# A change to a kernel

A Trainium2 kernel in Tile. Each change is traced through the code before it is run; then its result is given, and at the end why.

## The inputs

From the reference program:

~~~python
D_MODEL = 1024
BATCH = 1
SEQ = 256
DEPTH = 2
N_BRANCH = 4
W_BRANCH = 256
NORM_EPS = 1e-6
S5_GROUP = 16
S5_GROUPS = W_BRANCH // S5_GROUP
S5_STATE = 64
ATT_HEADS = 4
ATT_DIM = W_BRANCH // ATT_HEADS
IDX_HEADS = 4
IDX_DIM = 32
TOPK_MAX = 256
Q_BLOCK = 128
ROPE_THETA = 10000.0
RG_BLOCKS = 4
RG_BDIM = W_BRANCH // RG_BLOCKS
RG_C = 8.0
CONV_WIDTH = 4
RW_HEADS = 4
RW_DIM = W_BRANCH // RW_HEADS
RW_DECAY_LORA = 32
RW_A_LORA = 32
RW_GATE_LORA = 64
RW_GN_EPS = 64e-5
RW_WIDTHS = (W_BRANCH, W_BRANCH, W_BRANCH, RW_DECAY_LORA, RW_A_LORA, RW_GATE_LORA)
RW_COLS = 3 * W_BRANCH + RW_DECAY_LORA + RW_A_LORA + RW_GATE_LORA
IN_WIDTHS = (W_BRANCH,
             W_BRANCH, W_BRANCH, W_BRANCH,
             IDX_HEADS * IDX_DIM, IDX_DIM, IDX_HEADS,
             W_BRANCH, W_BRANCH,
             RW_COLS)
D_IN = 6 * W_BRANCH + IDX_HEADS * IDX_DIM + IDX_DIM + IDX_HEADS + RW_COLS
N_EXPERTS = 16
N_GROUPS = 4
EXP_PER_GROUP = N_EXPERTS // N_GROUPS
TOP_K = 2
~~~

The reference program's inputs, by name, type and shape:

~~~text
x: float32 [1, 256, 1024]
c: float32 [1, 1024]
positions: int32 [1, 256]
ada_w: float32 [2, 1024, 6144]
ada_b: float32 [2, 6144]
mix_norm_g: float32 [2, 1024]
w_in: float32 [2, 1024, 2596]
gate_w: float32 [2, 1024, 4096]
gate_b: float32 [2, 4096]
branch_w: float32 [2, 4, 256, 1024]
out_w: float32 [2, 1024, 1024]
s5_lam_re: float32 [2, 16, 64]
s5_lam_im: float32 [2, 16, 64]
s5_log_step: float32 [2, 16]
s5_b_re: float32 [2, 16, 64, 16]
s5_b_im: float32 [2, 16, 64, 16]
s5_c_re: float32 [2, 16, 16, 64]
s5_c_im: float32 [2, 16, 16, 64]
s5_d: float32 [2, 256]
s5_glu_w: float32 [2, 256, 256]
s5_glu_b: float32 [2, 256]
rg_conv_w: float32 [2, 4, 256]
rg_conv_b: float32 [2, 256]
rg_wr: float32 [2, 4, 64, 64]
rg_br: float32 [2, 4, 64]
rg_wi: float32 [2, 4, 64, 64]
rg_bi: float32 [2, 4, 64]
rg_lam: float32 [2, 256]
rw_mu: float32 [2, 896]
rw_w0: float32 [2, 256]
rw_w_up: float32 [2, 32, 256]
rw_a0: float32 [2, 256]
rw_a_up: float32 [2, 32, 256]
rw_g_up: float32 [2, 64, 256]
rw_k_k: float32 [2, 256]
rw_k_a: float32 [2, 256]
rw_r_k: float32 [2, 4, 64]
rw_gn_w: float32 [2, 256]
rw_gn_b: float32 [2, 256]
ffn_norm_g: float32 [2, 1024]
router_w: float32 [1024, 16]
router_b: float32 [16]
exp_w1: float32 [2, 16, 1024, 512]
exp_w3: float32 [2, 16, 1024, 512]
exp_w2: float32 [2, 16, 512, 1024]
final_norm_g: float32 [1024]
~~~

## The kernel

This version passes the check below. Parts that the changes do not touch are left out, as marked.

~~~python
import math
from contextlib import ExitStack
import numpy as np
import concourse.bass as bass
import concourse.tile as tile
from concourse import mybir
from concourse.bass import ds
F32 = mybir.dt.float32
BF16 = mybir.dt.bfloat16
I32 = mybir.dt.int32
F32R = mybir.dt.float32r
AF = mybir.ActivationFunctionType
OP = mybir.AluOpType
AX = mybir.AxisListType
ET = mybir.EngineType
P = 128
L, D, T = 2, 1024, 256
W = 256
KT = D // P
NE, NPAIR, DE = 16, 8, 512
# ... lines 21 to 27 stand in the diff
PSB = dict(acc=3, mx=2, rw=3)
TM = (164, 256, 256, 256)
ROUND = 12582912.0
BIG, TINY = 1.0e30, 2.0 ** -126
MASKED = -3.0e38
TAKEN = -3.4e38
COLS = [("mix_g", 8), ("ffn_g", 8), ("gate_b", 32), ("lam_re", 8), ("lam_im", 8), ("log_step", 8),
# ... lines 35 to 50 left out
def emit(tc, I, out):
    with ExitStack() as ctx:
        _emit(ctx, tc, I, out)
def flat(ap):
    n = len(ap.shape)
    if n == 2:
        return ap
    names = " ".join("abcd"[: n - 1])
    return ap.rearrange(f"p {names} -> p ({names})")
def bc(ap, shape):
    return ap.to_broadcast(list(shape))
class Pages:
    def __init__(self, pool, name, n):
        self.tiles = [pool.tile([P, 2048], F32, tag=f"{name}{i}", name=f"{name}{i}") for i in range(n)]
        self.free_pages = list(range(n))
        self.slots = []
        self.used = {}
        self.owner = {}
    def page(self):
        i = self.free_pages.pop(0)
        return i
    def take(self, shape, dt=F32):
        n = 1
        for d in shape[1:]:
            n *= d
        k = (n + 511) // 512
        if k > 2:
            i = self.page()
            raw, own = self.tiles[i][:, 0:n], (i, None)
        else:
            got = None
            if k == 1:
                if not self.slots:
                    i = self.page()
                    self.used[i] = 0
                    self.slots += [(i, j) for j in range(4)]
                got = self.slots.pop(0)
            else:
                for q in self.slots:
                    if q[1] % 2 == 0 and (q[0], q[1] + 1) in self.slots:
                        got = q
                        self.slots.remove(q)
                        self.slots.remove((q[0], q[1] + 1))
                        break
                if got is None:
                    i = self.page()
                    self.used[i] = 0
                    self.slots += [(i, j) for j in range(2, 4)]
                    got = (i, 0)
            i, j = got
            self.used[i] += k
            raw, own = self.tiles[i][:, 512 * j:512 * j + n], (i, (j, k))
        if dt != F32:
            raw = raw.bitcast(dt)
            assert raw.shape[1] == n
        ap = raw
        if len(shape) > 2:
            names = "abcde"[: len(shape) - 1]
            ap = raw.rearrange(f"p ({' '.join(names)}) -> p {' '.join(names)}", **dict(zip(names, shape[1:])))
        self.owner[id(ap)] = (ap, own)
        return ap
    def free(self, *aps):
        for ap in aps:
            _, (i, s) = self.owner.pop(id(ap))
            if s is None:
# ... lines 116 to 119 left out
            self.used[i] -= k
            if not self.used[i]:
                self.slots = [q for q in self.slots if q[0] != i]
                self.free_pages.append(i)
def _emit(ctx, tc, I, out):
    nc = tc.nc
    V, S, G, PE = nc.vector, nc.scalar, nc.gpsimd, nc.tensor
    const = ctx.enter_context(tc.tile_pool(name="const", bufs=1))
    small = ctx.enter_context(tc.tile_pool(name="small", bufs=2))
    psp = ctx.enter_context(tc.tile_pool(name="psp", bufs=1, space=bass.MemoryType.PSUM))
    hH, hL = (const.tile([P, 2048], F32R, tag=n, name=n) for n in ("h_hi", "h_lo"))
    R = Pages(const, "ring", NR)
    M = Pages(const, "page", NM)
    uid = [0]
    def ct(name, shape, dt=F32):
        return const.tile(list(shape), dt, tag=name, name=name)
    def sm(tag, shape, dt=F32, bufs=2):
        uid[0] += 1
        return small.tile(list(shape), dt, tag=tag, name=f"{tag}_{uid[0]}", bufs=bufs)
    def wt(tag):
        uid[0] += 1
        return small.tile([P, 1024], F32R, tag=tag, name=f"{tag}_{uid[0]}", bufs=NW)
    def pt(tag, shape):
# ... lines 143 to 149 stand in the diff
        plan, k, ng, seen = [], 0, len(groups), [0] * 4
        for c in PLAN:
            if c.isdigit():
                plan += adas[k:k + ng] + [("gate", l, seen[int(c)], int(c))]
                k += ng
                seen[int(c)] += 1
            else:
                plan.append(("br", l, "abcd".index(c)))
        return plan
    for kt in range(KT):
        order.append((("ada", 0, 0, kt), I["ada_w"][0, 0, kt], 2048))
        if kt == XAT:
            order.append((("x",), I["x"].rearrange("(a p) d -> p a d", p=P), None))
    for l in range(L):
# ... lines 164 to 167 left out
        for b, n in enumerate(TM):
            order.append((("tm", l, b), I["w_tm"][l, b], KT * n))
        for b in range(3):
            order.append((("fm", l, b), I["w_fm"][l, b], 2048))
        for key in fill_plan(l):
            order.append((key, I[{"br": "branch"}.get(key[0], key[0]) + "_w"][key[1:]], 2048))
        for k2 in range(4):
            order.append((("out", l, k2), I["out_w"][l, k2], 2048))
        for pr in range(NPAIR + 1):
            if pr < NPAIR:
                order.extend((("w13", l, pr, kt), I["w13"][l, pr, kt], 2048) for kt in range(KT))
            if pr:
                order.extend((("w2", l, pr - 1, ft), I["w2"][l, pr - 1, ft], 2048) for ft in range(4))
    def issue():
        key, src, n = order[state["next"]]
        if n is None:
            state["next"] += 1
            t = M.take(list(src.shape))
            nc.sync.dma_start(t, src)
            loaded[key] = (t, M)
            return True
        pages = R if R.free_pages else M if state["wide"] and len(M.free_pages) > state["keep"] else None
        if pages is None:
            return False
        state["next"] += 1
        t = pages.take([P, 2048])
        nc.sync.dma_start(t[:, :n], src[:, :n])
        loaded[key] = (t, pages)
        return True
# ... lines 197 to 203 stand in the diff
    def get(key):
        if key not in loaded:
            ahead()
        return loaded[key][0]
    def done(*keys):
        for key in keys:
            t, pages = loaded.pop(key)
            pages.free(t)
        ahead()
# ... lines 213 to 218 stand in the diff
    for l in range(L):
        c = ct(f"cols{l}", [P, NCOL])
        nc.scalar.dma_start(c, I["cols"][l])
        cols.append(c)
    def col(l, name, i=0, n=1):
        o = COL[name][0] + i
        return cols[l][:, o:o + n]
    pos_i = ct("pos_i", [P, 2], I32)
    nc.scalar.dma_start(pos_i, I["pos"])
    freq = ct("freq", [P, 48])
    nc.scalar.dma_start(freq, row("freq", 48))
    rtb = ct("rtb", [P, NE])
    nc.scalar.dma_start(rtb, row("router_b", NE))
    rtw = ct("rtw", [P, KT, NE])
    nc.scalar.dma_start(rtw, I["router_w"])
    rel = M.take([P, P])
    G.iota(rel, pattern=[[1, P]], base=0, channel_multiplier=-1, allow_small_or_imprecise_dtypes=True)
    identr = ct("identr", [P, P], F32R)
    V.tensor_scalar(identr, rel, 0.0, None, op0=OP.is_equal)
    ident = identr.bitcast(F32)
    before = ct("before", [P, P], BF16)
    V.tensor_scalar(before, rel, 0.0, None, op0=OP.is_gt)
    M.free(rel)
    ones_b = ct("ones_b", [P, P], BF16)
    V.memset(ones_b, 1.0)
    blk1 = ct("blk1", [P, P])
# ... lines 245 to 247 left out
    slots, t = ct("slots", [P, 2 * P], BF16), M.take([P, 2 * P])
    G.iota(t, pattern=[[1, 2 * P]], base=0, channel_multiplier=0, allow_small_or_imprecise_dtypes=True)
# ... lines 250 to 252 left out
    G.iota(ti, pattern=[[1, 64]], base=0, channel_multiplier=0)
    for j in range(2):
        G.iota(si[64 * j:64 * j + 64], pattern=[[0, 64]], base=0, channel_multiplier=1)
    m2 = ct("m2", [P, 2, 64])
    V.tensor_tensor(m2[:, 0], ti, si, OP.is_gt)
    V.tensor_tensor(m2[:, 1], ti, si, OP.is_ge)
    eye = ct("eye", [P, 64])
    V.tensor_tensor(eye, ti, si, OP.is_equal)
    V.tensor_tensor(si, ti, si, OP.bitwise_xor)
    lev = ct("lev", [P, 6, 64], BF16)
    for k in range(6):
        V.tensor_scalar(ti, si, k, None, op0=OP.logical_shift_right)
        V.scalar_tensor_tensor(lev[:, k], ti, 1.0, m2[:, 0], op0=OP.is_equal, op1=OP.mult)
    M.free(si, ti)
    code16 = ct("code16", [P, NE])
    G.iota(code16, pattern=[[-1, NE]], base=NE, channel_multiplier=0, allow_small_or_imprecise_dtypes=True)
    ebase = ct("ebase", [P, NE])
    for e0, b_ in ((0, 32), (8, 96)):
        G.iota(ebase[:, e0:e0 + 8], pattern=[[P, 8]], base=b_, channel_multiplier=0, allow_small_or_imprecise_dtypes=True)
    tie = ct("tie", [P, 4, 4])
# ... lines 273 to 276 left out
    cw_c = ct("cw_c", [P, 1])
# ... lines 278 to 281 left out
        V.tensor_scalar(i, a.bitcast(I32), 1, None, op0=OP.logical_shift_right)
# ... lines 283 to 290 left out
    def rsqrt1(o, a, tag):
        i, t, h = sm(tag + "i", [P, 1], I32), sm(tag + "t", [P, 1]), sm(tag + "h", [P, 1])
        V.tensor_scalar(i, a.bitcast(I32), 1, None, op0=OP.logical_shift_right)
        V.tensor_scalar(h, a, -0.5, None, op0=OP.mult)
        V.tensor_scalar(i, i, -1.0, float(0x5F3759DF), op0=OP.mult, op1=OP.add)
        y = i.bitcast(F32)
        for k in range(3):
            V.tensor_scalar(t, y, y, h, op0=OP.mult, op1=OP.mult)
            nx = o if k == 2 else sm(tag + f"y{k}", [P, 1])
            V.scalar_tensor_tensor(nx, t, 1.5, y, op0=OP.add, op1=OP.mult)
            y = nx
    def mean_square(t, s0, s1, u):
        V.tensor_scalar(u, s0, 1.0 / D, 1e-6, op0=OP.mult, op1=OP.add)
        V.scalar_tensor_tensor(t, s1, 1.0 / D, u, op0=OP.mult, op1=OP.add)
# ... lines 305 to 332 left out
        V.tensor_scalar(q, q, 1.0, None, op0=OP.add)
# ... lines 334 to 369 left out
        V.tensor_scalar(p, p, 1.0, None, op0=OP.add)
        V.tensor_scalar(n, n, 127.0, 8388608.0, op0=OP.add, op1=OP.mult)
# ... lines 372 to 374 left out
    def log1p_twice(o, q, t, s):
        V.tensor_scalar(o, q, 2.0, None, op0=OP.add)
        V.reciprocal(o, o)
        V.tensor_tensor(o, o, q, OP.mult)
        V.tensor_tensor(t, o, o, OP.mult)
        V.tensor_scalar(s, t, 4.0 / 17, 4.0 / 15, op0=OP.mult, op1=OP.add)
        for c in (13, 11, 9, 7, 5, 3):
            V.tensor_tensor(s, s, t, OP.mult)
            V.tensor_scalar(s, s, 4.0 / c, None, op0=OP.add)
# ... lines 384 to 395 stand in the diff
    G.memset(ones_f, 1.0)
    def ada(l, g, kt):
        early = (l, g) in EARLY
        if kt == 0:
            b = M.take([P, 512])
            G.memset(b, 0.0)
            nc.scalar.dma_start(b[0:P:32, :], I["ada_b"][l, g])
            part[l, g] = b, pt("acc", [P, 512]) if early else M.take([P, 2048])
        b, p = part[l, g]
        w = get(("ada", l, g, kt))
        if early:
            for j in range(4):
                PE.matmul(p[32 * j:32 * j + 32, :], csil[:, kt, :], w[:, 512 * j:512 * j + 512],
                          start=kt == 0, stop=kt == KT - 1)
        else:
            for j in range(4):
                js = slice(512 * j, 512 * j + 512)
                if kt == 0:
                    S.activation(p[:, js], w[:, js], AF.Copy, scale=csil[:, kt, 0:1])
                else:
                    V.scalar_tensor_tensor(p[:, js], w[:, js], csil[:, kt, 0:1], p[:, js], op0=OP.mult, op1=OP.add)
        done(("ada", l, g, kt))
        if kt == KT - 1:
            if not early:
                a, p = p, pt("acc", [P, 512])
# ... lines 421 to 432 left out
    def ada_rows(o, r, j0):
        for j in range(2):
            p = pt("mx", [P, 512])
            q = slice(32 * (j0 + j), 32 * (j0 + j) + 1)
            PE.matmul(p, ones_f[q, :], r[q, :], start=True, stop=True)
            S.activation(o[:, 512 * j:512 * j + 512], p, AF.Copy, scale=0.5)
    def mod_values(l, g, r):
        o = ada_cols(r)
        if g < 2:
            sh = sm(f"shift{g}", [P, KT])
            V.tensor_copy(sh, flat(o[:, 2 * g:2 * g + 2, :]))
            mod[l, "shift", g] = sh
        if g != 1:
            sc = sm(f"scale{g}", [P, KT])
            j = 2 if g == 0 else 0
            V.scalar_tensor_tensor(sc, flat(o[:, j:j + 2, :]), 1.0, col(l, "mix_g" if g == 0 else "ffn_g", 0, 8),
                                   op0=OP.add, op1=OP.mult)
            mod[l, "scale", g // 2] = sc
# ... lines 451 to 454 left out
        if g == 2:
            rs, t = sm("rtws", [P, KT, NE], F32, 1), M.take([P, KT, NE])
            V.tensor_tensor(rs, rtw, bc(mod[l, "scale", 1][:, :, None], [P, KT, NE]), OP.mult)
            V.tensor_tensor(t, rtw, bc(mod[l, "shift", 1][:, :, None], [P, KT, NE]), OP.mult)
            p = pt("mx", [P, NE])
            for kt in range(KT):
                PE.matmul(p, ones_f, t[:, kt], start=kt == 0, stop=kt == KT - 1)
# ... lines 462 to 464 left out
            mod[l, "router"] = rs, rb
    def gate_rows(l, i):
        r = mod[l, "rows", i]
        o = M.take([P, 2, 512])
        ada_rows(flat(o), r, 2 * i)
        M.free(r)
        return flat(o), o
    def squares(ss, x, a, f):
        q = M.take([P, 512])
        S.activation(q, x[:, a, 512 * f:512 * f + 512], AF.Square, accum_out=ss[a][:, f:f + 1])
        M.free(q)
    def rstd(ss, a):
        t, r, u = sm(f"ss1{a}", [P, 1]), sm(f"rstd{a}", [P, 1]), sm(f"ss0{a}", [P, 1])
        mean_square(t, ss[a][:, 0:1], ss[a][:, 1:2], u)
        rsqrt1(r, t, f"rs{a}")
        return r
    def square_sums():
        return [sm(f"ss{a}", [P, 2]) for a in range(2)]
    def norms(x):
        ss = square_sums()
        for a in range(2):
            for f in range(2):
                squares(ss, x, a, f)
        return [rstd(ss, a) for a in range(2)]
    def modT(x, rs, sc, sh, put):
        def one(kt, o, p):
            if kt % 2:
                S.activation(o, p, AF.Identity, scale=sc[:, kt:kt + 1], bias=sh[:, kt:kt + 1])
# ... lines 493 to 495 left out
        for a in range(2):
            S.activation(xh[a][0], x[:, a, 0:512], AF.Copy, scale=rs[a])
            V.tensor_scalar(xh[a][1], x[:, a, 512:D], rs[a], None, op0=OP.mult)
        for k2 in range(KT // 2):
# ... lines 500 to 507 left out
    def halves(hi, lo, a):
        S.activation(hi, a, AF.Copy)
        V.tensor_tensor(lo, a, hi.bitcast(F32), OP.subtract)
    def modT_halves(x, rs, sc, sh):
        def put(k2, p, one):
# ... lines 513 to 515 left out
            halves(hH[:, 512 * k2:512 * k2 + 512], hL[:, 512 * k2:512 * k2 + 512], flat(t))
            M.free(t)
        modT(x, rs, sc, sh, put)
    def hs(h, kt, a=None):
        return h[:, T * kt:T * kt + T] if a is None else h[:, T * kt + P * a:T * kt + P * a + P]
    def chunks(key, n):
        w = get(key)
        for c in range(2):
            hi, lo = wt("whi"), wt("wlo")
            halves(hi[:, :4 * n], lo[:, :4 * n], w[:, 4 * n * c:4 * n * c + 4 * n])
            if c:
                done(key)
            yield 4 * c, hi, lo
    def three(p, kt, wh, wl, first, last, a=None):
        for i, (w, h) in enumerate(((wh, hH), (wh, hL), (wl, hH))):
            x_ = hs(h, kt, a)
            f = dict(start=first and i == 0, stop=last and i == 2)
            if a is None:
# ... lines 534 to 536 left out
    def feat_steps(p, key, nb):
        n = nb * P
        for k0, hi, lo in chunks(key, n):
            for b in range(nb):
                for k in range(4):
                    q = slice(n * k + P * b, n * k + P * b + P)
                    three(p[:, b], k0 + k, hi[:, q], lo[:, q], b + k0 + k == 0, b + k0 + k == nb - 1 + KT - 1)
                    if k % 2:
                        yield
    def feat_mm(key, nb):
        p = pt("acc", [P, nb, T])
        for _ in feat_steps(p, key, nb):
            pass
        return p
    posf = ct("posf", [P, 2])
# ... lines 552 to 556 left out
    sins, coss = ct("sins", [P, 96 + NS]), ct("coss", [P, 96 + NS])
    rsin, rcos = (t[:, 0:96].rearrange("p (a f) -> p a f", a=2) for t in (sins, coss))
    sn5, cs5 = (t[:, 96:96 + NS].rearrange("p (l j) -> p l j", l=L) for t in (sins, coss))
    s5r = ct("s5r", [P, L, 8])
    s5c = ct("s5c", [P, L, 2, 8])
    rgsp = ct("rgsp", [P, L, 2])
    rghb = ct("rghb", [P, L, 4])
    hgb = ct("hgb", [P, L, 32])
    def prep():
        sh, s3 = [P, NS], [P, L, 8]
        lre, lim, a, b, sn, cs = (sm(f"s5p{k}", s3, F32, 1) for k in range(6))
        ne = NS + 2 * L
        ei, eo = sm("prei", [P, ne], F32, 1), sm("preo", [P, ne], F32, 1)
        lam = sm("prla", [P, 2 * L], F32, 1)
        for l in range(L):
            V.tensor_copy(ei[:, 8 * l:8 * l + 8], col(l, "log_step", 0, 8))
            V.tensor_copy(lam[:, 2 * l:2 * l + 2], col(l, "rg_lam", 0, 2))
            V.tensor_copy(lim[:, l], col(l, "lam_im", 0, 8))
            V.tensor_copy(lre[:, l], col(l, "lam_re", 0, 8))
        V.scalar_tensor_tensor(ei[:, NS:ne], lam, -1.0, lam, op0=OP.mult, op1=OP.min)
        exp_acc(eo, ei, [P, ne])
        st = eo[:, 0:NS].rearrange("p (l j) -> p l j", l=L)
        V.tensor_tensor(ang[:, 96:96 + NS], flat(lim), eo[:, 0:NS], OP.mult)
        V.tensor_tensor(a, lre, st, OP.mult)
        sincos(sins, coss, ang, [P, 96 + NS])
        M.free(ang)
        exp_acc(flat(s5r), flat(a), sh)
        V.tensor_tensor(cs, cs5, s5r, OP.mult)
        V.tensor_scalar(cs, cs, -1.0, None, op0=OP.add)
        V.tensor_tensor(sn, sn5, s5r, OP.mult)
        den, ls = st, ei[:, 0:NS].rearrange("p (l j) -> p l j", l=L)
        V.tensor_tensor(a, lre, lre, OP.mult)
        V.tensor_tensor(b, lim, lim, OP.mult)
        V.tensor_tensor(den, a, b, OP.add)
        V.reciprocal(den, den)
        V.tensor_tensor(a, cs, lre, OP.mult)
        V.tensor_tensor(b, sn, lim, OP.mult)
        V.tensor_tensor(a, a, b, OP.add)
        V.tensor_tensor(a, a, den, OP.mult)
        V.tensor_tensor(b, sn, lre, OP.mult)
        V.tensor_tensor(ls, cs, lim, OP.mult)
        V.tensor_tensor(b, b, ls, OP.subtract)
        V.tensor_tensor(b, b, den, OP.mult)
        for l in range(L):
            V.tensor_copy(s5c[:, l, 0], a[:, l])
            V.tensor_copy(s5c[:, l, 1], b[:, l])
        t1, t2 = sm("prt1", [P, 2 * L], F32, 1), sm("prt2", [P, 2 * L], F32, 1)
        log1p_twice(flat(rgsp), eo[:, NS:ne], t1, t2)
        V.tensor_scalar(lam, lam, -2.0, 0.0, op0=OP.mult, op1=OP.max)
        V.tensor_tensor(flat(rgsp), flat(rgsp), lam, OP.add)
        for l in range(L):
            V.tensor_scalar(rghb[:, l, 0:2], col(l, "rg_br", 0, 2), 0.5, None, op0=OP.mult)
            V.tensor_scalar(rghb[:, l, 2:4], col(l, "rg_bi", 0, 2), 0.5, None, op0=OP.mult)
            V.tensor_scalar(hgb[:, l], col(l, "gate_b", 0, 32), 0.5, None, op0=OP.mult)
    def s5_tables(l, tabs):
        cs, sn = M.take([P, 8, T]), M.take([P, 8, T])
        tt = M.take([P, 8, P])
        G.memset(cs[:, :, 0:1], 1.0)
        G.memset(sn[:, :, 0:1], 0.0)
        ec, es = cs5[:, l], sn5[:, l]
        n = 1
        while n < T:
            t1, sh = tt[:, :, 0:n], [P, 8, n]
            ecb, esb = bc(ec[:, :, None], sh), bc(es[:, :, None], sh)
            c0, s0, c1, s1 = cs[:, :, 0:n], sn[:, :, 0:n], cs[:, :, n:2 * n], sn[:, :, n:2 * n]
            G.tensor_tensor(t1, s0, esb, OP.mult)
            G.tensor_tensor(c1, c0, ecb, OP.mult)
            G.tensor_tensor(c1, c1, t1, OP.subtract)
            G.tensor_tensor(t1, c0, esb, OP.mult)
            G.tensor_tensor(s1, s0, ecb, OP.mult)
            G.tensor_tensor(s1, s1, t1, OP.add)
            if 2 * n < T:
                e2 = sm("s5e2", [P, 2, 8])
                t2 = sm("s5t2", [P, 8])
                G.tensor_tensor(t2, es, es, OP.mult)
                G.tensor_tensor(e2[:, 0], ec, ec, OP.mult)
                G.tensor_tensor(e2[:, 0], e2[:, 0], t2, OP.subtract)
                G.tensor_tensor(t2, ec, es, OP.mult)
                G.tensor_scalar(e2[:, 1], t2, 2.0, None, op0=OP.mult)
                ec, es = e2[:, 0], e2[:, 1]
            n *= 2
            yield
        M.free(tt)
        tabs += [cs, sn]
    B2, C8 = [P, 2, T], [P, 8, 64]
    def others(l, m, tabs, brs):
        dp = {}
        yield from dsa_in(l, dp)
        u, X, gt = M.take(B2), M.take(B2), M.take(B2)
        for b, o in enumerate((u, X, gt)):
            S.activation(o, feat_mm(("fm", l, b), 2), AF.Copy)
            yield
        state["fill"] = True
        yield from dsa(l, dp, brs)
        while not tabs:
            yield
        yield from s5(l, u, m, tabs, brs)
        yield from rglru(l, X, gt, m, brs)
# ... lines 655 to 663 left out
    def rwkv(l, m, brs):
# ... lines 665 to 708 left out
        S.activation(d, d, AF.Tanh, scale=CW, bias=cw_c)
        V.tensor_scalar(d, d, 1.0, None, op0=OP.add)
# ... lines 711 to 720 left out
        S.activation(av, av, AF.Copy, scale=0.5, bias=0.5)
# ... lines 722 to 754 left out
        be = M.take(C8)
# ... lines 756 to 766 left out
        PE.matmul(flat(pbo), blk1, flat(bo), start=True, stop=True)
# ... lines 768 to 867 left out
        mean, var, rs = sm("rwmu", [P, 8]), sm("rwvar", [P, 8]), sm("rwrs", [P, 8])
# ... lines 869 to 887 left out
        brs[3] = o
# ... lines 889 to 1016 left out
        brs[1] = o
# ... lines 1018 to 1020 left out
        S.activation(q, q, AF.Copy, scale=0.044715, bias=1.0)
        V.tensor_tensor(q, q, y, OP.mult)
        S.activation(q, q, AF.Tanh, scale=math.sqrt(2.0 / math.pi))
        V.scalar_tensor_tensor(o, q, 1.0, y, op0=OP.add, op1=OP.mult)
        M.free(q)
    def s5(l, u, m, tabs, brs):
# ... lines 1027 to 1041 left out
        py = pt("mx", B2)
        for blk in range(2):
            ww = []
            for j in range(4 * blk, 4 * blk + 4):
# ... lines 1046 to 1059 left out
                G.tensor_tensor(z2, w, snb, OP.mult)
# ... lines 1061 to 1087 left out
        for h in range(2):
            S.activation(o[:, h], pg[:, h], AF.Tanh, scale=0.25, bias=hb[:, h:h + 1])
        V.scalar_tensor_tensor(o, o, 1.0, g2, op0=OP.add, op1=OP.mult)
        V.tensor_scalar(o, o, 0.25, None, op0=OP.mult)
        M.free(g2, cs, sn)
        brs[0] = o
        yield
    def rglru(l, X, gt, m, brs):
        xc = M.take(B2)
        for h in range(2):
            S.activation(xc[:, h], X[:, h], AF.Identity, scale=col(l, "conv_w", 6 + h), bias=col(l, "conv_b", h))
# ... lines 1099 to 1104 left out
        for nm, o0 in (("rg_wr", 0), ("rg_wi", 2)):
            w = m(nm).rearrange("p (b c) -> p b c", b=2)
            p = pt("mx", B2)
            for b in range(2):
                for j in range(2):
                    q = slice(64 * j, 64 * j + 64)
                    PE.matmul(p[q, b, :], w[q, b, :], xc[q, b, :], start=True, stop=True)
            t = M.take(B2)
            for h in range(2):
                S.activation(t[:, h], p[:, h], AF.Tanh, scale=0.5, bias=rghb[:, l, o0 + h:o0 + h + 1])
# ... lines 1115 to 1117 left out
        for h in range(2):
            S.activation(tr[:, h], tr[:, h], AF.Tanh, scale=rgsp[:, l, h:h + 1], bias=rgsp[:, l, h:h + 1])
        Rr = M.take(B2)
        V.tensor_scalar(Rr, tr, 1.0, None, op0=OP.add)
# ... lines 1122 to 1124 left out
        V.scalar_tensor_tensor(xc, ti_, 1.0, xc, op0=OP.add, op1=OP.mult)
# ... lines 1126 to 1134 left out
        V.scalar_tensor_tensor(o, o, 0.5, g2, op0=OP.mult, op1=OP.mult)
        M.free(gt, g2)
        brs[2] = o
    s3 = [P, 2, NE]
    def fill(l, brs, mix):
        ts, gates, late = {}, 0, 1
        for key in fill_plan(l):
            if key[0] == "ada":
                ada(*key[1:])
                yield
            elif key[0] == "br":
                n = key[2]
                while brs[n] is None:
                    yield
                yield from merge(key, brs[n], ts, mix, gates == 16 and late)
                M.free(brs[n])
                late += gates == 16
            else:
                dp, n = key[2:]
                gates += 1
                while len(M.free_pages) < state["spare"] and not M.slots:
                    yield
                t = ts[n, dp] = M.take(B2)
                p = pt("acc", B2)
                yield from feat_steps(p, key, 2)
                for b in range(2):
                    i = 8 * n + 2 * dp + b
                    S.activation(t[:, b], p[:, b], AF.Tanh, scale=0.5, bias=hgb[:, l, i:i + 1])
    def merge(key, br, ts, mix, late):
        w = get(key).rearrange("p (k c) -> p k c", k=2)
        if late:
            bh, bl = (h[:, 2048 - 512 * late:2560 - 512 * late].rearrange("p (k t) -> p k t", k=2) for h in (hH, hL))
            halves(bh, bl, br)
        for dp in range(4):
            p = pt("acc", B2)
# ... lines 1170 to 1172 left out
            for b in range(2):
                for kt in range(2):
# ... lines 1175 to 1178 left out
                    else:
                        o = T * dp + P * b
                        PE.matmul(p[:, b], w[:, kt, o:o + P], br[:, kt], start=kt == 0, stop=kt == 1)
            if dp == (2 if late else 3):
                done(key)
            t = ts.pop((key[2], dp))
            V.scalar_tensor_tensor(t, t, 1.0, p, op0=OP.add, op1=OP.mult)
            if dp in mix:
                G.tensor_tensor(mix[dp], mix[dp], t, OP.add)
# ... lines 1188 to 1191 left out
    def mix_halves(mix, dp):
        q = slice(512 * dp, 512 * dp + 512)
        halves(hH[:, q], hL[:, q], flat(mix[dp]))
        M.free(mix[dp])
    def out_proj(l, x):
        keys = [("out", l, k2) for k2 in range(4)]
        gate1, g1 = gate_rows(l, 0)
        rs, rb = mod[l, "router"]
        lg = sm("molg", s3, F32, 1)
        banks, ss, plg = {}, sm("ss", [P, 2, 2]), [pt("rw", [P, NE]) for _ in range(2)]
# ... lines 1202 to 1206 left out
        def product(h, k2, tiles, wh, wl):
            for a in tiles:
                if k2 == 0:
                    banks[a, h] = pt("acc", [P, 512])
# ... lines 1211 to 1215 left out
        def add(a, h):
            xT = M.take([P, 4, P])
            hs = slice(512 * h, 512 * h + 512)
            t = M.take([P, 512])
            V.tensor_tensor(t, banks[a, h], gate1[:, hs], OP.mult)
            (V if a or h else G).tensor_tensor(x[:, a, hs], x[:, a, hs], t, OP.add)
            S.activation(t, x[:, a, hs], AF.Square, accum_out=ss[:, h, a:a + 1])
            M.free(t)
            p = pt("mx", [P, 4, P])
            for c in range(4):
                PE.transpose(p[:, c], x[:, a, 512 * h + P * c:512 * h + P * c + P], ident)
            V.tensor_copy(xT, p)
            for c in range(4):
                PE.matmul(plg[a], xT[:, c], rs[:, 4 * h + c], start=h + c == 0, stop=h + c == 4)
            M.free(xT)
        def logits(a):
            u, t, r, q = sm("ssu", [P, 1]), sm("sst", [P, 1]), sm("rstd", [P, 1]), slice(D * a, D * a + D)
            mean_square(t, ss[:, 0, a:a + 1], ss[:, 1, a:a + 1], u)
            rsqrt1(r, t, f"rs{a}")
            V.scalar_tensor_tensor(lg[:, a], plg[a], r, rb, op0=OP.mult, op1=OP.add)
            S.activation(lg[:, a], lg[:, a], AF.Tanh, scale=0.5)
            return r
        def values(a, r):
            q = slice(D * a, D * a + D)
            S.activation(hH[:, q], x[:, a], AF.Copy, scale=r)
            V.scalar_tensor_tensor(hL[:, q], x[:, a], r, hH[:, q].bitcast(F32), op0=OP.mult, op1=OP.subtract)
        todo = [(h, k2) for h in range(2) for k2 in range(4)]
        after = {4: (0, 0), 5: (1, 0)}
        have = [halved(*todo[0])]
        for i, (h, k2) in enumerate(todo[:-2]):
            have.append(halved(*todo[i + 1]))
            product(h, k2, (0, 1), *have.pop(0))
# ... lines 1248 to 1267 left out
    def route(l, lg):
        sg, bi = sm("mosg", s3, F32, 1), sm("mobi", s3, F32, 1)
        V.tensor_scalar(sg, lg, 0.5, 0.5, op0=OP.mult, op1=OP.add)
# ... lines 1271 to 1276 left out
        V.tensor_reduce(flat(gs), pairs, AX.X, OP.max)
# ... lines 1278 to 1281 left out
        V.tensor_scalar(gh, flat(gr), 0.0, None, op0=OP.is_equal)
        oh = sm("mooh", [P, 2, 2, NE], F32, 1)
        ghb, g4 = bc(gh[:, :, None], [P, 8, 4]), [oh[:, i].rearrange("p a (g e) -> p (a g) e", e=4) for i in range(2)]
# ... lines 1285 to 1300 left out
        sid, wts = sm("mosid", [P, 2, 2]), sm("mow", [P, 2, 2])
        V.tensor_tensor(t4, oh, bc(sl[:, None], sh4), OP.mult)
        V.tensor_reduce(sid, t4, AX.X, OP.add)
        cnt, sel = sm("mocnt", [P, NE], F32, 1), sm("mosel", [P, 3, NPAIR], F32, 1)
        regi = sm("moregi", [P, NPAIR + 1], I32)
        V.tensor_copy(cnt, pk[:, 2])
        V.tensor_scalar(sel[:, 0], cnt[:, 8:16], 32.0, None, op0=OP.is_gt)
        V.tensor_scalar(regi[:, 0:NPAIR], sel[:, 0], 1024.0, None, op0=OP.mult)
# ... lines 1309 to 1311 left out
        V.tensor_reduce(sel[:, 0, 0:1], flat(sel[:, 1:3]), AX.X, OP.max)
        V.tensor_copy(regi[:, NPAIR:NPAIR + 1], sel[:, 0, 0:1])
        dn, u4 = sm("modn", [P, 2], F32, 1), M.take([P, 2, 2, NE])
        V.tensor_tensor(u4, oh, bc(sg[:, None], sh4), OP.mult)
        V.tensor_reduce(wts, u4, AX.X, OP.add)
        M.free(u4)
        V.tensor_tensor(dn, wts[:, 0], wts[:, 1], OP.add)
        V.reciprocal(dn, dn)
        V.tensor_tensor(wts, wts, bc(dn[:, None, :], [P, 2, 2]), OP.mult)
        used, ok = sm("mowu", [P, 2, 2]), sm("mook", [P, 1])
        V.tensor_scalar(ok, sel[:, 0, 0:1], -1.0, 1.0, op0=OP.mult, op1=OP.add)
        V.tensor_scalar(used, wts, ok, None, op0=OP.mult)
        return oh, sid, wts, used, regi
    def swiglu(h1, h3):
        a, b = M.take([P, 512]), M.take([P, 512])
        S.activation(a, h1, AF.Tanh, scale=0.5)
        V.scalar_tensor_tensor(b, a, 1.0, h1, op0=OP.add, op1=OP.mult)
        V.tensor_tensor(b, b, h3, OP.mult)
        M.free(a)
        return b
    def turn(b, tag="rw"):
        p = pt(tag, [P, 4, P])
        for c in range(4):
            PE.transpose(p[:, c, :], b[:, P * c:P * c + P], ident)
        gT = M.take([P, 4, P])
        S.activation(gT, p, AF.Copy)
        M.free(b)
        return gT
    def gather(l, pp, sid, wts, o):
        sc, sh = mod[l, "scale", 1], mod[l, "shift", 1]
        both = wt("whi")
        oh, ohT = (both[:, o:o + 512].rearrange("p (a s) -> p a s", a=2) for o in (0, 512))
        sp = sid
        if pp:
            sp = sm("mosp", [P, 2, 2])
            V.tensor_scalar(sp, sid, -256.0 * pp, None, op0=OP.add)
        for a in range(2):
            V.tensor_scalar(oh[:, a], slots, sp[:, 0, a:a + 1], None, op0=OP.is_equal)
            V.scalar_tensor_tensor(oh[:, a], slots, sp[:, 1, a:a + 1], oh[:, a].bitcast(F32), op0=OP.is_equal, op1=OP.add)
        xg = o["xg"] = M.take([P, KT, 2 * P])
        for kt in range(KT):
            p = pt("mx", [P, 2 * P])
            for i, (a, h) in enumerate(((0, hH), (0, hL), (1, hH), (1, hL))):
                PE.matmul(p, h[:, D * a + P * kt:D * a + P * kt + P], oh[:, a], start=i == 0, stop=i == 3)
            if kt % 2:
                S.activation(xg[:, kt], p, AF.Identity, scale=sc[:, kt:kt + 1], bias=sh[:, kt:kt + 1])
            else:
                V.tensor_scalar(xg[:, kt], p, sc[:, kt:kt + 1], sh[:, kt:kt + 1], op0=OP.mult, op1=OP.add)
            yield
        cw, t = M.take([P, 2, 2 * P]), M.take([P, 2, 2 * P])
# ... lines 1362 to 1368 stand in the diff
            for a in range(2):
                PE.matmul(p[:, i, P * a:P * a + P], oh[:, a, P * i:P * i + P], identr, start=True, stop=True)
        S.activation(ohT, p, AF.Copy)
        p = pt("rw", [P, 2])
        for i in range(2):
            for a in range(2):
                PE.matmul(p[:, i:i + 1], cw[:, a, P * i:P * i + P], ones_f[:, 0:1], start=a == 0, stop=a == 1)
        V.tensor_copy(w, p)
        M.free(t, cw)
    def combine(x, oh, yh, yl, ss=None):
        for a in range(2):
            for f in range(2):
                fs = slice(512 * f, 512 * f + 512)
                p = pt("acc", [P, 512])
                for y in (yh, yl):
                    PE.matmul(p, oh[:, P * a:P * a + P], y[:, fs], start=y is yh, stop=y is yl)
# ... lines 1385 to 1391 stand in the diff
            steps = None
            if i == 0:
                o = packs[pp] = {}
                steps = gather(l, pp, sid, used, o)
            rv = nc.values_load(regi[0:1, pr:pr + 1], engines=[ET.PE], min_val=0, max_val=1024,
                                skip_runtime_bounds_check_because="it is 1024 times a comparison's result")
            offs = regs[pr] = (rv, 0, 0, 1024)
            hh = [pt("rw" if i else "acc", [P, 512]) for _ in range(2)]
            for kt in range(KT):
                if steps:
                    next(steps)
                xg = packs[pp]["xg"]
                w = get(("w13", l, pr, kt))
                for f in range(2):
                    for g in range(4):
                        PE.matmul(hh[f][32 * g:32 * g + 32, :], xg[:, kt, P * i + 32 * g:P * i + 32 * g + 32],
                                  w[:, ds(offs[g] + 512 * f, 512)], start=kt == 0, stop=kt == KT - 1)
                done(("w13", l, pr, kt))
            if steps:
# ... lines 1411 to 1416 stand in the diff
            gT = turn(hidden.pop(pr), "acc" if i else "rw")
            yp = [pt("mx", [P, 512]) for _ in range(2)]
            for ft in range(4):
                w = get(("w2", l, pr, ft))
                for f in range(2):
                    for g in range(4):
                        PE.matmul(yp[f][32 * g:32 * g + 32, :], gT[:, ft, 32 * g:32 * g + 32],
# ... lines 1424 to 1429 stand in the diff
                V.scalar_tensor_tensor(t, yp[f], o["w"][:, i:i + 1], gate2[:, fs], op0=OP.mult, op1=OP.mult)
                halves(yh[:, fs], yl[:, fs], t)
                M.free(t)
# ... lines 1433 to 1451 stand in the diff
        def put(k2, p, one):
            for k in range(2):
                one(2 * k2 + k, hT[:, 2 * k2 + k], p[:, k])
        modT(x, rs, mod[l, "scale", 1], mod[l, "shift", 1], put)
        comb, t = sm("decb", s3, F32, 1), sm("det", s3, F32, 1)
        for a in range(2):
            V.tensor_scalar(comb[:, a], oh[:, 0, a], wts[:, 0, a:a + 1], None, op0=OP.mult)
            V.scalar_tensor_tensor(comb[:, a], oh[:, 1, a], wts[:, 1, a:a + 1], comb[:, a], op0=OP.mult, op1=OP.add)
        code = sm("deco", [P, 1], F32, 1)
        V.memset(code, float(NE))
        with tc.For_i(0, NPAIR, 1) as it:
            for s_ in range(2):
                cc, oe, wc = sm("decc", [P, 1], F32, 1), sm("deoe", [P, NE], F32, 1), sm("dewc", [P, 2], F32, 1)
                V.tensor_scalar(cc, code, -8.0 * s_, None, op0=OP.add)
                V.tensor_scalar(oe, code16, cc, None, op0=OP.is_equal)
                V.tensor_tensor(t, comb, bc(oe[:, None, :], s3), OP.mult)
                V.tensor_reduce(wc, t, AX.X, OP.add)
                for a in range(2):
                    hh = [pt("acc", [P, 512]) for _ in range(2)]
                    for kt in range(KT):
                        w = M.take([P, 1024])
                        nc.sync.dma_start(w, I["w13"][l, ds(it, 1), kt, :, 1024 * s_:1024 * s_ + 1024].rearrange("o p c -> (o p) c"))
                        for f in range(2):
                            PE.matmul(hh[f], hT[:, kt, P * a:P * a + P], w[:, 512 * f:512 * f + 512],
                                      start=kt == 0, stop=kt == KT - 1)
                        M.free(w)
                    gT = turn(swiglu(hh[0], hh[1]))
                    yp = [pt("mx", [P, 512]) for _ in range(2)]
                    for ft in range(4):
                        w = M.take([P, 1024])
                        nc.sync.dma_start(w, I["w2"][l, ds(it, 1), ft, :, 1024 * s_:1024 * s_ + 1024].rearrange("o p c -> (o p) c"))
                        for f in range(2):
                            PE.matmul(yp[f], gT[:, ft], w[:, 512 * f:512 * f + 512], start=ft == 0, stop=ft == 3)
                        M.free(w)
                    M.free(gT)
                    for f in range(2):
                        y = M.take([P, 512])
                        fs = slice(512 * f, 512 * f + 512)
                        V.tensor_tensor(y, yp[f], gate2[:, fs], OP.mult)
                        V.scalar_tensor_tensor(x[:, a, fs], y, wc[:, a:a + 1], x[:, a, fs], op0=OP.mult, op1=OP.add)
                        M.free(y)
            V.tensor_scalar(code, code, -1.0, None, op0=OP.add)
# ... lines 1494 to 1511 stand in the diff
            steps += 1
# ... lines 1513 to 1521 stand in the diff
            pass
        done(("mats", l))
        for dp in range(4):
            mix_halves(mix, dp)
# ... lines 1526 to 1539 stand in the diff
    o = {}
    o["c"] = f("c").reshape(KT, P).T
    o["x"] = f("x").reshape(T, D)
    o["pos"] = f("positions").reshape(2, P).T
    o["ada_w"] = f("ada_w").reshape(L, KT, P, 3, 2048).transpose(0, 3, 1, 2, 4)
    o["ada_b"] = f("ada_b").reshape(L, 3, 4, 512)
    w = f("w_in")
    u, q, k, v, iq, ik, iw, rx, rg, rw = np.split(w, np.cumsum([256, 256, 256, 256, 128, 32, 4, 256, 256]), axis=-1)
    def feat(a, nb):
        n = a.shape[-1] // nb
        return a.reshape(L, KT, P, nb, n).transpose(0, 3, 2, 1, 4).reshape(L, nb, P, KT * n)
# ... lines 1551 to 1555 left out
    for b, a in enumerate((np.concatenate([iq, ik, iw], axis=-1), q, k, v)):
        tm[:, b, :, :KT * a.shape[-1]] = feat(a, 1)[:, 0]
    o["w_tm"] = tm
    o["w_fm"] = np.stack([feat(a, 1)[:, 0] for a in (u, rx, rg)], axis=1)
    gw = f("gate_w").reshape(L, KT, P, 4, 4, 256)
    o["gate_w"] = gw.transpose(0, 4, 3, 2, 1, 5).reshape(L, 4, 4, P, 2048)
    o["branch_w"] = f("branch_w").reshape(L, 4, 2, P, D).transpose(0, 1, 3, 2, 4).reshape(L, 4, P, 2048)
    o["out_w"] = f("out_w").reshape(L, 4, 2, P, D).transpose(0, 1, 3, 2, 4).reshape(L, 4, P, 2048)
    w1 = f("exp_w1").reshape(L, 2, NPAIR, KT, P, DE)
    w3 = f("exp_w3").reshape(L, 2, NPAIR, KT, P, DE)
    o["w13"] = np.stack([w1, w3], axis=0).transpose(1, 3, 4, 5, 2, 0, 6).reshape(L, NPAIR, KT, P, 2048)
    o["w2"] = f("exp_w2").reshape(L, 2, NPAIR, 4, P, D).transpose(0, 2, 3, 4, 1, 5).reshape(L, NPAIR, 4, P, 2048)
    o["router_w"] = f("router_w").reshape(KT, P, NE).transpose(1, 0, 2)
    o["router_b"] = f("router_b")
    o["final_g"] = f("final_norm_g")
# ... lines 1571 to 1610 left out
def kernel(**inputs):
# ... lines 1612 to 1615 left out
    I = {k[3:]: nc.dram_tensor(k, a.shape, mybir.dt.from_np(a.dtype), kind="ExternalInput").ap() for k, a in arrays.items()}
    out = nc.dram_tensor("out", (T, D), F32, kind="ExternalOutput").ap()
# ... lines 1618 to 1620 left out
    return r.results[0]["out"].reshape(1, T, D)
~~~

## The check

Each version is built for the chip and then run in the instruction-level simulator with its race detector on. The run must end, and the outputs must be finite and agree with the reference within bounds. A version can fail by a data race, a semaphore race, a deadlock, NaN or inf, wrong values, a read of memory that it has not written, or a refusal by the build. The simulator fills memory that was never written with NaN and refuses most reads of bytes that still belong to an earlier tile. Tile gives a tile its slot at its first write; tiles of one tag take their slots in the order in which the code first writes them, while other ready work may be reordered; a deadlock over slots is found when the kernel is built. The race detector takes semaphore waits and drains, with what follows from them, as order. Queue order serves between TensorE's matmuls and transposes, except in the row-tile case below; on another engine it does not order a compute instruction's write after an earlier compute instruction's read, whatever the distance. It also counts as data races, when nothing orders them, two engines on one PSUM bank and 32-partition quadrant, reads included; two matmuls from different row tiles of one tiling mode into one bank and quadrant; and two Pool instructions in which different Q7 cores both read or both write the same 16 partitions, the cores being counted from each operand's start partition. A wait on an engine's compute instruction covers its earlier compute instructions. Most reads of SBUF or PSUM bytes last written under another tensor's name are refused, padding included.

## Change 1, to the kernel above

~~~diff
--- before.py
+++ after.py
@@ -21,7 +21,7 @@
 EARLY = [(0, 0), (1, 0)]
 NW = 2
 NR, NM = 5, 15
-KEEP = 1
+KEEP, FREE0 = 1, 6
 FILL, SPARE = (2, 2, 2, 2, 1, 3, 3), 2
 XAT, MAT_AT = 3, 3
 PLAN = "1311330100b0322d22ac"
@@ -143,7 +143,7 @@
         uid[0] += 1
         return psp.tile(list(shape), F32, tag=tag, name=f"{tag}_{uid[0]}", bufs=PSB[tag])
     order, loaded = [], {}
-    state = dict(next=0, wide=False)
+    state = dict(next=0, wide=True, keep=FREE0)
     def fill_plan(l):
         groups = [(l, 1), (l, 2)] + ([(l + 1, 0)] if l + 1 < L else [])
         adas = [("ada", ll, g, kt) for ll, g in groups for kt in range(KT)]
@@ -197,7 +197,7 @@
     def ahead():
         while state["next"] < len(order):
             key = order[state["next"]][0]
-            if state["wide"] and key[0] not in ("br", "out", "w13", "w2", "gate", "ada"):
+            if state["wide"] and key[0] not in ("br", "out", "w13", "w2", "gate", "ada", "x"):
                 state["wide"] = False
             if not issue():
                 break
@@ -213,6 +213,12 @@
     cin = ct("cin", [P, KT])
     nc.scalar.dma_start(cin, I["c"])
     ahead()
+    csil = ct("csil", [P, KT, 32])
+    G.memset(csil, 0.0)
+    cth = ct("cth", [P, KT])
+    S.activation(cth, cin, AF.Tanh, scale=0.5)
+    V.scalar_tensor_tensor(cth, cth, 1.0, cin, op0=OP.add, op1=OP.mult)
+    lead = V.tensor_scalar(csil[:, :, 0], cth, 0.5, None, op0=OP.mult)
     def row(name, n):
         return bass.AP(tensor=I[name].tensor, offset=I[name].offset, ap=[[0, P], [1, n]])
     cols = []
@@ -384,12 +390,6 @@
         V.tensor_tensor(s, s, t, OP.mult)
         V.tensor_scalar(s, s, 4.0, None, op0=OP.add)
         V.tensor_tensor(o, s, o, OP.mult)
-    csil = ct("csil", [P, KT, 32])
-    G.memset(csil, 0.0)
-    cth = ct("cth", [P, KT])
-    S.activation(cth, cin, AF.Tanh, scale=0.5)
-    V.scalar_tensor_tensor(cth, cth, 1.0, cin, op0=OP.add, op1=OP.mult)
-    V.tensor_scalar(csil[:, :, 0], cth, 0.5, None, op0=OP.mult)
     mod = {}
     part = {}
     ones_f = ct("ones_f", [P, P])
@@ -1362,7 +1362,7 @@
         for a in range(2):
             V.tensor_scalar(t[:, a], slots, sp[:, 0, a:a + 1], wts[:, 0, a:a + 1], op0=OP.is_equal, op1=OP.mult)
             V.tensor_scalar(cw[:, a], slots, sp[:, 1, a:a + 1], wts[:, 1, a:a + 1], op0=OP.is_equal, op1=OP.mult)
-        G.tensor_tensor(cw, cw, t, OP.add)
+        V.tensor_tensor(cw, cw, t, OP.add)
         p, w = pt("rw", [P, 2, 2 * P]), sm("moslw", [P, 2])
         o.update(oh=ohT, w=w)
         for i in range(2):
@@ -1385,7 +1385,8 @@
                 V.tensor_tensor(x[:, a, fs], x[:, a, fs], p, OP.add)
                 if ss:
                     squares(ss, x, a, f)
-    def experts(l, x, oh, sid, wts, used, regi, gate2):
+    scaled = {}
+    def experts(l, x, oh, sid, wts, used, regi, gate2, beside):
         packs, regs, hidden, outs = {}, {}, {}, {}
         def first(pr):
             i, pp = pr % 2, pr // 2
@@ -1411,6 +1412,11 @@
                 next(steps, None)
             else:
                 M.free(xg)
+            if pr == NPAIR - 1:
+                ov = nc.values_load(regi[0:1, NPAIR:NPAIR + 1], min_val=0, max_val=1,
+                                    skip_runtime_bounds_check_because="it is a comparison's result")
+                with tc.If(ov > 0):
+                    dense(l, x, oh, wts, gate2)
             hidden[pr] = swiglu(hh[0], hh[1])
         def second(pr):
             i, o, offs = pr % 2, packs[pr // 2], regs.pop(pr)
@@ -1424,6 +1430,8 @@
                                   w[:, ds(offs[g] + 512 * f, 512)], start=ft == 0, stop=ft == 3)
                 done(("w2", l, pr, ft))
             M.free(gT)
+            if pr == NPAIR - 1:
+                combine(x, *outs.pop(pr - 1))
             yh, yl = wt("wlo"), wt("wlo")
             for f in range(2):
                 fs, t = slice(512 * f, 512 * f + 512), M.take([P, 512])
@@ -1433,19 +1441,31 @@
             outs[pr] = o["oh"][:, i], yh, yl
         first(0)
         for pr in range(NPAIR):
+            if pr == NPAIR - 4:
+                state["keep"] = KEEP + 3
+            if pr == NPAIR - 3:
+                for _ in beside:
+                    pass
+                if l + 1 == L:
+                    fin = scaled["g"] = flat(M.take([P, 2, 512]))
+                    nc.scalar.dma_start(fin, row("final_g", D))
             if pr + 1 < NPAIR:
                 first(pr + 1)
-            if pr:
-                combine(x, *outs.pop(pr - 1))
-            if pr == NPAIR - 1:
-                ov = nc.values_load(regi[0:1, NPAIR:NPAIR + 1], min_val=0, max_val=1,
-                                    skip_runtime_bounds_check_because="it is a comparison's result")
-                with tc.If(ov > 0):
-                    dense(l, x, oh, wts, gate2)
+                if pr:
+                    combine(x, *outs.pop(pr - 1))
             second(pr)
         ss = square_sums()
         combine(x, *outs.pop(NPAIR - 1), ss)
-        return [rstd(ss, a) for a in range(2)]
+        if l + 1 < L:
+            return [rstd(ss, a) for a in range(2)]
+        rs = [None] * 2
+        for a, n in ((0, 2), (1, 1)):
+            for f in range(n):
+                fs = slice(512 * f, 512 * f + 512)
+                scaled[a, f] = M.take([P, 512])
+                V.tensor_tensor(scaled[a, f], x[:, a, fs], fin[:, fs], OP.mult)
+            rs[a] = rstd(ss, a)
+        return rs
     def dense(l, x, oh, wts, gate2):
         rs = norms(x)
         hT = M.take([P, KT, T])
@@ -1494,18 +1514,23 @@
         M.free(hT)
     x = get(("x",))
     rs = norms(x)
+    tables = {l: [] for l in range(L)}
     for kt in range(KT):
         ada(0, 0, kt)
-    prep()
     for l in range(L):
         modT_halves(x, rs, mod[l, "scale", 0], mod[l, "shift", 0])
+        if l == 0:
+            prep()
         def m(name):
             o, n = MAT[name]
             return get(("mats", l))[:, o:o + n]
         brs, mix = [None] * 4, {}
         state["fill"], state["spare"] = False, SPARE
-        tabs = []
-        chains = [rwkv(l, m, brs), others(l, m, tabs, brs), s5_tables(l, tabs)]
+        mixers = ExitStack()
+        if l == 0:
+            mixers.enter_context(tc.issue_after(lead.ins))
+        tabs = tables[l]
+        chains = [rwkv(l, m, brs), others(l, m, tabs, brs)] + ([] if tabs else [s5_tables(l, tabs)])
         fl = fill(l, brs, mix)
         steps = 0
         while chains:
@@ -1513,9 +1538,10 @@
             for c in list(chains):
                 if next(c, chains) is chains:
                     chains.remove(c)
-                if state["fill"] and len(chains) < 3:
+                if state["fill"] and tabs:
                     for _ in range(FILL[min(steps // 8, 6)]):
                         next(fl, None)
+        mixers.close()
         state["spare"] = 0
         state["wide"], state["keep"] = True, KEEP
         for _ in fl:
@@ -1526,14 +1552,15 @@
         lg = out_proj(l, x)
         gate2, g2 = gate_rows(l, 1)
         oh, sid, wts, used, regi = route(l, lg)
-        rs = experts(l, x, oh, sid, wts, used, regi, gate2)
+        rs = experts(l, x, oh, sid, wts, used, regi, gate2, s5_tables(l + 1, tables[l + 1]) if l + 1 < L else ())
         M.free(g2)
-    fin = flat(M.take([P, 2, 512]))
-    nc.scalar.dma_start(fin, row("final_g", D))
     for a in range(2):
         for f in range(2):
             fs = slice(512 * f, 512 * f + 512)
-            V.scalar_tensor_tensor(x[:, a, fs], x[:, a, fs], rs[a], fin[:, fs], op0=OP.mult, op1=OP.mult)
+            if a and f:
+                V.scalar_tensor_tensor(x[:, a, fs], x[:, a, fs], rs[a], scaled["g"][:, fs], op0=OP.mult, op1=OP.mult)
+            else:
+                S.activation(x[:, a, fs], scaled[a, f], AF.Copy, scale=rs[a])
             nc.sync.dma_start(out[P * a:P * a + P, fs], x[:, a, fs])
 def layout(i):
     f = lambda n: np.asarray(i[n])
~~~

### Trace

1. The diff, hunk by hunk.
- `FREE0 = 6`; `state` starts `wide=True, keep=6`; `"x"` joins the keys that keep `wide`. These touch the page lists `R` (5) and `M` (15).
- The `csil`/`cth` block moves up behind the first `ahead()`; its last instruction is named `lead`.
- `gather`: the `cw` add moves from GpSimd to VectorE, SBUF operands.
- `experts`: new `beside` and `scaled`. The `tc.If`/`dense` block moves into `first(7)` before `swiglu`. `combine` of pair 6 moves into `second(7)`. `keep` becomes 4 at pr 4; tables and `fin` come at pr 5. PSUM tags `acc` (3), `mx` (2), `rw` (3); SBUF tags `whi`, `wlo` (2 each).
- Main body: `tables`, `prep()` after the first `modT_halves`, `tc.issue_after(lead.ins)`, the fill condition `tabs`, and a final scaling split between ScalarE and VectorE.

2. First `ahead()`, by hand. The order is ada 0..3, x, ada 4..7, then the keys of lines 164 to 167 (left out).
- ada 0..3 take four `R` pages. x takes an `M` page (14 free). ada 4 takes the last `R` page.
- ada 5, 6, 7 take `M` pages, since 14, 13, 12 all exceed 6; 11 remain.
- The first key outside the list clears `wide`, and `R` is empty, so `issue` returns False. If the hidden keys are further `ada` keys, taking stops at 6 free.
- `rel` and the other constants need one or two slots at a time, so 6 free pages serve them.
- `done` frees through the stored `pages`, so each page returns to its own list.

3. The moved `csil` block uses `cin`, `ct`, `V`, `S` and `G`, all defined above it. `G.memset(csil, 0.0)` precedes the write of column 0 and the matmul reads on the same tile, and Tile draws those edges. `lead` is traced before every mixer instruction, so the `issue_after` edges point backwards in trace order. `lead` depends on the `cin` DMA, the `csil` memset and `cth`; no cycle can pass through it.

4. `prep()` now follows `modT_halves` of layer 0. Does anything earlier read its outputs (`s5r`, `s5c`, `rgsp`, `rghb`, `hgb`, `sins`, `coss`)? The printed `ada`, `mod_values` and `modT` read `csil`, `col(...)` and `mod`, none of those. The mixers are created after `prep()`. `ang` is held longer, one slot.

5. `V.tensor_tensor(cw, cw, t, OP.add)`: two fp32 SBUF inputs from partition 0, both written just above on VectorE. Legal.

6. Does moving `dense` reorder the arithmetic? Old order at pr 7: combine 6, dense, second 7, combine 7. New order: dense (inside `first(7)` at pr 6), combine 5, second 6, combine 6, combine 7. `dense` calls `norms(x)` on the current x. With overflow, `ok = 1 - sel[:, 0, 0:1]` is 0, `used` is 0, and each combine adds zero, so x is unchanged in either order. Without overflow `dense` does not run. Values agree.

7. PSUM slots around the `If`. `first(7)` has i = 1, so `hh` is two `rw` tiles, written before the block and read by `swiglu` after it. `rw` has 3 slots.
- Earlier `rw` uses: `second(pr)` calls `turn(..., "acc" if i else "rw")`; `second(4)` used `rw` and released it at the `gT` copy. `first(5)`'s `hh` were released by its `swiglu`. `second(5)` turns on `acc`. `gather` for pp 3 ran in `first(6)`, and its `rw` tiles are read there.
- So two `rw` slots are held across the block and one is free.
- Inside `dense`: `turn(swiglu(...))` takes one `rw` tile, read by `S.activation(gT, p, AF.Copy)` before the next is needed; one slot suffices, serially.
- `acc`: `first(6)`'s `hh` were read by `swiglu` before; all three are free for `dense`'s two. `mx`: `second(5)`'s `yp` are consumed before the block.
No slot cycle forms. The held banks differ from the free one, so no bank pair collides.

8. `wlo` slots (2). `second(pr)` takes `yh, yl`, both slots, released by `combine(pr)`.
- pr 0: first 1, second 0. pr 1: first 2, combine 0, second 1. pr 6: first 7, combine 5, second 6.
- At the `If`, pair 5's `yh, yl` are written before and read after. The printed `dense` lines take no `wt` tile; its `put` writes `hT`. Lines 500 to 507 of `modT` are left out.
- pr 7: `second(7)` runs its matmuls into both `mx` slots, then `combine(6)` on `acc`, then `wt("wlo")` twice. `combine(6)` needs only `acc`, where `turn`'s tile was released at the `gT` copy. It frees `wlo`, then the halves read `yp`. No cycle.
- `whi`: `both` of pp 2 and pp 3 are live across the block, two slots, with no third request there.

9. `M` pages at the block. Prefetch leaves at least 1 page free before pr 4, and at least 4 for takes after `keep = KEEP + 3`.
- At pr 5, layer 0, `s5_tables` takes `cs`, `sn` (2048 each, a page each) and `tt` (1024, two slots), then frees `tt`. Layer 1 takes `fin` (two slots).
- Between pr 4 and pr 5, `first(5)` and `second(4)` free 12 weight pages, `second(3)` having run before; `M`-resident ones return until more than 4 are free. By pr 5 about four pages are free, enough for three.
- By `first(7)` all eight `w13` pages of pair 7 are freed and `M.free(xg)` runs before the block. `dense` needs `hT` (one page), `xh`, `w` and swiglu slots: about three pages. With `keep` 4 this fits. An exact count needs lines 116 to 119 and 500 to 507, which are left out.

10. Layer 1 with ready tables. `tables[1]` is filled by `tabs += [cs, sn]` when `beside` is exhausted, so `chains` has two members and the fill condition holds once `state["fill"]` is set. In layer 0, `tabs` fills on the same `next` that ends the chain, which matches the old `len(chains) < 3` unless another chain ended first. In layer 1 `cs`, `sn` now occupy two pages from the start of the layer, as they did when `s5_tables` began at step one; `tt` is no longer live. Fill may start earlier, guarded by `state["spare"]`. `cs5[:, 1]` was written by `prep()` for both layers. `s5` frees `cs, sn`.

11. Final scaling. `fin` is loaded at pr 5 of the last layer and never freed, so its slots stay its own. `scaled[0,0]`, `[0,1]`, `[1,0]` hold `x * fin` after `combine(7)`. The last loop writes `scaled * rs[a]` for those three and `x * rs * fin` for (1,1): the same product. ScalarE's write of x follows VectorE's reads through Tile's edges on the page tile. `fin` is bound in `experts` at pr 5, before use.

12. Weighing. No printed line yields a certain fault. The riskiest new point is the `If` with two `rw` tiles and both `wlo` slots held across it: `PSB`'s `rw=3` leaves `turn` one slot, and `dense` asks for no `wlo`. Second is page exhaustion at build, held off by `state["keep"] = KEEP + 3` and `M.free(xg)` before the block. The forecast is a pass, with a build refusal or slot deadlock as the residual risk.

Verdict before the run: it passes the check (chance of passing: 66 in 100).

### Result

The version deadlocked.

~~~text
DeadlockException: Deadlock detected!
Tile rw_583_5480 (needed by I-5347, BassTileConditionalBlock from kernel.py::1418) is waiting for a slot of tag 'rw' of pool 'psp' (bufs=3); only 2 of that tag's slots are held (by rw_551_5269, rw_552_5270), but this control-flow block can't start until as many are free as its body uses.
If the tiles on a line above must be live at the same time, raise bufs= for their tag or give some of them another tag.
  line 1645, in kernel: with tile.TileContext(nc) as tc:
~~~

## Trying a fix

The message says that the conditional block waits for `rw` slots: `rw_551_5269` and `rw_552_5270` hold two of the three, and `rw_583_5480` is a tile the body needs. Change 1 put the `tc.If` inside `first(7)` ahead of `hidden[pr] = swiglu(hh[0], hh[1])`. There i = 1, so `hh` is two `rw` tiles, written before the block and last read after it. `dense` traces four `turn(swiglu(...))` calls, each with an `rw` tile, and the block needs as many slots free at its start as its body uses, never more than the tag's `bufs`; one free slot is too few. Step 7 counted serial reuse of one. A repair must release both `hh` tiles before the block. Moving the `swiglu` line up does that; `rw` at 4 slots would take another PSUM bank, with all eight already shared out. No other printed block has this slip.

~~~diff
--- before.py
+++ after.py
@@ -1413,4 +1413,5 @@
             else:
                 M.free(xg)
+            hidden[pr] = swiglu(hh[0], hh[1])
             if pr == NPAIR - 1:
                 ov = nc.values_load(regi[0:1, NPAIR:NPAIR + 1], min_val=0, max_val=1,
@@ -1418,5 +1419,4 @@
                 with tc.If(ov > 0):
                     dense(l, x, oh, wts, gate2)
-            hidden[pr] = swiglu(hh[0], hh[1])
         def second(pr):
             i, o, offs = pr % 2, packs[pr // 2], regs.pop(pr)
~~~

With `swiglu` first, both `hh` tiles have their last reader before the block, so all three `rw` slots can be free at its start. The block stays ahead of `second(6)` as the change intends. One more 512-column slot of `M` is held through `dense`; the just freed `xg` page likely covers it. The residual risk is a second tag: pair 5 still holds both `wlo` slots, and the left-out lines of `modT` might ask for one. Chance of passing: 77 in 100.

The patched version passed the check.

The run confirms that with `swiglu` ahead of the `tc.If` the block's slots can be had; the one try moved one line, so it was tested alone. The pass also bears out that the `wlo` slots held at the block stop nothing. The patched version was not run on a chip. The patch cures the fault for the check. It gives up leaving pair 7's `swiglu` until after the block and holds its result through `dense`. The sentence that a repair must release both `hh` tiles before the block is too strong: a tag argument at `dense`'s `turn` is another place, and the run does not show whether two free `rw` slots would be enough.

## Why change 1 failed

The message gives the deciding rule: a control-flow block can't start until as many slots of a tag are free as its body still needs, never more than the tag's `bufs`. How many `rw` slots this body uses is not printed, but it is more than the one left over.

The same `turn` line stands in the kernel before the change. There the block ran at pr 7, after `first(7)`'s `swiglu` had read both tiles, so no `rw` tile crossed it.

On a chip. The build stops while the instructions are being ordered, so no program exists and nothing reaches a chip.

The trace in hindsight. Step 7 reached the place and counted correctly: "two `rw` slots are held across the block and one is free". It then closed with "one slot suffices, serially" and "No slot cycle forms". That assumed the body of a `tc.If` draws and returns slots one at a time like straight-line code. A conditional block is scheduled as one unit, so its slot demand had to be set against the slots free at entry.

The printed code showed the conflict, though not the exact demand: the default tag of `turn` had to be counted inside `dense`, against an `hh` still unread.

Step 12 named this as the riskiest point but cleared it with "`rw=3` leaves `turn` one slot". Step 8's held `wlo` and `whi` slots also stand in the patched version, which passed. The trace named no second fault, and the run showed none.

To carry over. When a `tc.If` block is moved between a tile's write and its last read, compare, for each tag, the slots free at the block's entry with the slots of that tag its body may use (at most as many as the tiles it allocates, and never more than the tag's `bufs`), default tag arguments of helpers included. One free slot reused serially did not let this block start.
